# A change to a kernel

A Trainium2 kernel in raw Bass. Each change is traced through the code before it is run; then its result is given, and at the end why.

## The inputs

From the reference program:

~~~python
D_MODEL = 2048
BATCH = 1
SEQ = 256
DEPTH = 1
HEAD_DIM = 64
N_HEADS_TOTAL = D_MODEL // HEAD_DIM
N_HEADS_A = N_HEADS_TOTAL // 4
N_KV_A = N_HEADS_A // 4
N_HEADS_B = N_HEADS_TOTAL // 4
N_HEADS_C = N_HEADS_TOTAL // 2
BLOCK = 128
WINDOW_A = 128
DILATED_PAIRS = ((128, 1), (512, 4), (2048, 16))
N_BUCKETS = 32
T5_MAX_DIST = 2048
D_FF = 256 * (-(-(8 * D_MODEL // 3) // 256))
CONV_WIDTH = 3
EPS = 1e-6
NEG_INF = -1e30
A_Q = N_HEADS_A * HEAD_DIM
A_KV = N_KV_A * HEAD_DIM
B_W = N_HEADS_B * HEAD_DIM
C_W = N_HEADS_C * HEAD_DIM
IN_WIDTH = A_Q + 2 * A_KV + 3 * B_W + 3 * C_W
MIX_WIDTH = A_Q + B_W + C_W
DEPTH_2 = 2
GRID_W = 64
CTX_LEN = 256
N_MIXERS = 2
N_POOL_LAYERS = (DEPTH_2 + N_MIXERS - 1) // N_MIXERS
N_MLA_LAYERS = DEPTH_2 // N_MIXERS
POOL_WIDTH = D_MODEL
POOL_GROUPS = 4
POOL_GROUP_DIM = POOL_WIDTH // POOL_GROUPS
POOL_WINDOWS = (2, 4, 8, 16)
MLA_HEADS = 16
Q_LORA_RANK = 512
KV_LORA_RANK = 512
QK_NOPE_DIM = 128
QK_ROPE_DIM = 64
V_HEAD_DIM = 128
def setup_inputs(seed=0):
    out = dict(first_inputs(seed))
    for name, value in second_inputs(seed + 1).items():
        if name != "x":
            out[name + "_2"] = value
    return out
def setup_inputs(seed=0):
    import zlib
    import numpy as np
    out = dict(_drawn_inputs(seed))
    spreads = {}
    factors = {'a_q_gain': 6.169,
     'a_k_gain': 7.846,
     'a_sinks': 40.955,
     'c_q_gain': 4.794,
     'c_k_gain': 5.183,
     'mix_out_gain': 3.412,
     'ffn_norm': 4.783,
     'conv_b': 4.823,
     'ada_b_2': 35.284,
     'pool_b_grp_2': 64.0,
     'mla_q_norm_2': 34.713,
     'ctx_2': 2.82,
     'pre_norm_2': 5.004,
     'post_norm_2': 8.0,
     'pool_scale_2': 8.0,
     'mla_kv_norm_2': 8.0}
    for name, (base, spread) in spreads.items():
        noise = np.random.default_rng([zlib.crc32(name.encode()), seed]).standard_normal(out[name].shape)
        drawn = base * np.exp(spread * noise) if base else spread * noise
        out[name] = __import__('jax').numpy.asarray(drawn.astype(out[name].dtype))
    for name, factor in factors.items():
        out[name] = (out[name] * factor).astype(out[name].dtype)
    return out
~~~

## The kernel

This version passes the check below. Parts that the changes do not touch are left out, as marked.

~~~python
import math
from contextlib import ExitStack
import numpy as np
import concourse.bass as bass
from concourse import mybir
F32 = mybir.dt.float32
F32R = mybir.dt.float32r
ALU = mybir.AluOpType
ACT = mybir.ActivationFunctionType
AX_X = mybir.AxisListType.X
P = 128
KIB = 1024
D = 2048
KT = D // P
SEQ = 256
TT = SEQ // P
NT = 2 * TT
HD = 64
# ... lines 19 to 29 left out
N_TAB = HEADS_A + HEADS_C
EPS = 1e-6
NEG = -1e30
W = 512
W_IN = 448
RING = 4
CK_T = 2
CH = KT // CK_T
PAIR = 2
SHIFT_BUFS = 4
FREE = 1
Q_RANK, KV_RANK, NOPE, ROPE, VD, MLA_H = 512, 512, 128, 64, 128, 16
# ... lines 42 to 47 stand in the diff
MLA_SCALE = (NOPE + ROPE) ** -0.5
LAT, CTX = 0, 1
# ... lines 50 to 62 left out
POOL_OUT_ORDER = turn_order(2 * CH, evenly(2 * CH, 2 * CH))
PANEL_ORDER = turn_order(CH, [])
PLAIN_ORDER = turn_order(2 * CH, [])
# ... lines 66 to 74 left out
C_POOL_OUT = C_POOL + POOL_G // 2 * len(POOL_ORDER)
C_MLA = C_POOL_OUT + D // W // 2 * len(POOL_OUT_ORDER)
# ... lines 77 to 98 left out
V_CONV = [(0, 0), (1, 0), (2, 0)]
V_CONV_B = (3, 0)
V_ATTN, V_FFN, V_QN, V_KVN = (0, 88), (0, 104), (0, 120), (0, 124)
V_MIX, V_PRE0 = (1, 88), (1, 104)
V_PRE1, V_POST0 = (2, 88), (2, 104)
# ... lines 104 to 131 left out
    ident = np.concatenate([np.eye(P), -np.ones((P, P))], 1).astype(np.float32)
    before = np.where(i[:, None] < i[None, :], 0.0, NEG)
# ... lines 134 to 148 left out
    rope = np.stack([np.stack([cos, cos], 2), np.stack([-sin, sin], 2)], 1).reshape(TT, P, 2 * ROPE).transpose(1, 0, 2)
# ... lines 150 to 154 left out
        self.squared, self.mean, self.root, self.scaled, self.turned, self.shifted, self.hi_done, self.lo_done = (
            sem(f"norm_{name}") for name in self.NAMES)
        self.rows = self.means = self.scaled_rows = self.groups = self.shifts = 0
class Norm:
    def __init__(self, sig, src, xn, stats, hi, lo, nk, scale, shift=None, tmp=None, own_means=False, parts=None):
        self.src, self.xn, self.hi, self.lo, self.nk, self.scale, self.shift, self.tmp = src, xn, hi, lo, nk, scale, shift, tmp
        self.nt = len(src)
        self.parts = parts or [(0, self.nt)]
        self.per = 4 // self.nt if self.nt <= 4 else 1
        self.groups = nk // self.per
        self.ss, self.ms, self.rstd = stats
        self.squared, self.mean, self.root, self.scaled = sig.squared, sig.mean, sig.root, sig.scaled
        self.turned, self.shifted, self.hi_done, self.lo_done = sig.turned, sig.shifted, sig.hi_done, sig.lo_done
        self.rows0, self.means0, self.scaled0, self.groups0, self.groups_shifted0 = (
            sig.rows, sig.means, sig.scaled_rows, sig.groups, sig.shifts)
        self.all_groups = self.groups0 + self.groups
        if not own_means:
            sig.rows += self.nt
            sig.means += len(self.parts)
# ... lines 174 to 180 stand in the diff
        base = (nc.sbuf_base + 31) // 32 * 32
# ... lines 182 to 197 left out
        hi = keep("hi", [P, RING, CK_T, W], F32R)
        lo = keep("lo", [P, RING, CK_T, W], F32R)
        xres = keep("xres", [P, TT, D])
        ident2 = keep("ident2", [P, 2 * P])
        ident, negones = ident2[:, 0:P], ident2[:, P:2 * P]
        cols = keep("cols", [P, VEC_TILES * P])
        adat = keep("adat", [P, 2, 3 * KT, 2])
# ... lines 205 to 211 left out
        hscale = keep("hscale", [P, 2, KT])
# ... lines 213 to 221 left out
        bias = pl("bias", [P, N_TAB, SEQ])
# ... lines 223 to 255 left out
        xn4 = at(0)("xn4", [P, NT, D])
        pl = at(32)
        h4_hi = pl("h4_hi", [P, KT, NT * P], F32R)
        h4_lo = pl("h4_lo", [P, KT, NT * P], F32R)
# ... lines 260 to 264 left out
        shift_tmp = at(112)("shift_tmp", [P, SHIFT_BUFS, NT * P])
        y_hi = at(32)("y_hi", [P, KT, NT * P], F32R)
        y_lo = at(64)("y_lo", [P, KT, NT * P], F32R)
        ctx_res = at(0)("ctx_res", [P, TT, D])
        gate_rows = at(16)("gate_rows", [P, 2, D])
        yout = at(96)("yout", [P, NT, D])
        pl = at(64)
        proj_l = pl("proj_l", [P, TT, MLA_W])
        proj_c_at = pl.at
        proj_c = pl("proj_c", [P, TT, 2 * W_IN])
        k4_hi = at(0)("k4_hi", [P, KT, NT * P], F32R)
        k4_lo = at(32)("k4_lo", [P, KT, NT * P], F32R)
        xn4b = at(96)("xn4b", [P, NT, D])
        shift_tmpb = at(80)("shift_tmpb", [P, SHIFT_BUFS, NT * P])
# ... lines 279 to 283 left out
        rope = pl("rope", [P, TT, 2, ROPE])
        rot = pl.at
        kr = pl("kr", [P, NT, 2, P])
# ... lines 287 to 296 left out
        kr_hi = pl("kr_hi", [P, 2, NT * P], F32R)
# ... lines 298 to 314 left out
        ps = ctx.enter_context(nc.psum_tensor("ps", [P, 8, W], F32))
# ... lines 316 to 326 left out
        chunks_used = sem("chunks_used")
# ... lines 328 to 349 left out
        stats = lambda a, n: (ss[:, a:a + n], ms[:, a:a + n], rstd[:, a:a + n])
        norm_signals = NormSignals(sem)
        n_first = Norm(norm_signals, [xres[:, i, :] for i in range(TT)], xn_first, stats(0, TT), h_hi, h_lo, KT,
                       lambda k, s: col(V_ATTN, k))
        MIX = [(AQ, HEADS_A * HD, 0), (CQ, HEADS_C * HD, 1024), (BQ, HEADS_B * HD, 512)]
# ... lines 355 to 357 left out
        def load_panel(sp, c, slot0, w, col0, width, nk=KT):
            for j in range(nk // CK_T):
                load_chunk(sp, c + j, (slot0 + j) % RING, w[j * CK_T * P:(j + 1) * CK_T * P, bass.ds(col0, width)], width)
# ... lines 361 to 368 left out
        def his(act, first, i, step, a, b):
            for j in range(a, b):
                c = first + j
                if isinstance(i, int) and c + i * step >= N_CHUNKS:
                    continue
                if not is_ada(c):
                    split_hi(act, i * step + c, c % RING, i * (step // RING) + c // RING, ada_behind(c))
# ... lines 376 to 393 left out
        def los(dve, first, i, step, a, b, ada0=0, ada_step=0, slot=None):
            for j in range(a, b):
                c = first + j
                if isinstance(i, int) and c + i * step >= N_CHUNKS:
                    continue
                if is_ada(c):
                    m = STREAM[c][1]
                    n = i * ada_step + ada0 + m // CH
                    ada_chunk(dve, i * step + c, c % RING, i * (step // RING) + c // RING, n, m % CH,
                              m // CH % PAIR if slot is None else slot, n + 1 if slot is None else n + 2)
                else:
                    split_lo(dve, i * step + c, c % RING)
        def by_tokens(pe, c, slot, a_hi, a_lo, kt0, outs, width, first, last, ada=0):
# ... lines 407 to 413 left out
        def by_channels(pe, c, slot, a_hi, a_lo, kt0, bank0, first, last, ada=0):
# ... lines 415 to 421 left out
        def panel_by_tokens(pe, first, i, order, j0, a_hi, a_lo, outs, width, nk=KT, before=None):
            n = nk // CK_T
            for j in range(n):
                if before is not None:
                    before(j0 + j)
                at = first + place(order, j0 + j)
                by_tokens(pe, i * len(order) + at, at % RING, a_hi, a_lo, CK_T * j, outs, width, j == 0, j == n - 1, ada_behind(at))
# ... lines 429 to 437 left out
        def take_ada(dve, n, layer, bank, count=1):
# ... lines 439 to 443 left out
        def pair(half):
            return [(i, PAIR * half + i) for i in range(TT)]
        def used(n):
            return RING + n
        def norm_squares(act, n, wait, part=0, junk=None):
            tiles = [i for p in n.parts for i in range(*p)]
            for i in range(*n.parts[part]):
                wait(act, i)
                if tiles.index(i):
                    act.wait_ge(n.squared, n.rows0 + tiles.index(i))
                w = P * n.nk
                to = ps[:, 4:4 + (w + W - 1) // W, :].rearrange("p a b -> p (a b)")[:, 0:w] if junk is None else junk
                act.activation(to, n.src[i], ACT.Square, accum_out=n.ss[:, i:i + 1]).then_inc(n.squared, 1)
        def norm_mean(dve, n, part=0):
            sl = slice(*n.parts[part])
            dve.wait_ge(n.squared, n.rows0 + sum(b - a for a, b in n.parts[:part + 1]))
            dve.tensor_scalar(n.ms[:, sl], n.ss[:, sl], 1.0 / (P * n.nk), EPS, ALU.mult, ALU.add).then_inc(n.mean, 1)
        def norm_root(pool, n, part=0):
            sl = slice(*n.parts[part])
            pool.wait_ge(n.mean, n.means0 + part + 1)
            pool.tensor_tensor(n.rstd[:, sl], n.ms[:, sl], halves[:, sl], ALU.pow).then_inc(n.root, 1)
        def norm_apply(dve, n, part=0):
            dve.wait_ge(n.root, n.means0 + part + 1)
            for i in range(*n.parts[part]):
                dve.tensor_scalar(n.xn(i) if callable(n.xn) else n.xn[:, i, :], n.src[i], n.rstd[:, i:i + 1], None,
                                  ALU.mult).then_inc(n.scaled, 1)
        TURN_BANKS = 4
        def norm_turn(pe, n, first=0, end=None):
            for g in range(first, n.groups if end is None else end):
                if g == 0 and len(n.parts) > 1:
                    pe.wait_ge(n.scaled, n.scaled0 + n.nt)
                if g >= TURN_BANKS:
                    pe.wait_ge(n.lo_done, n.groups0 + g - TURN_BANKS + 1)
                for m in range(n.per):
                    for i in range(n.nt):
                        if g == 0 and m == 0 and len(n.parts) == 1:
                            pe.wait_ge(n.scaled, n.scaled0 + i + 1)
                        src = n.xn(i) if callable(n.xn) else n.xn[:, i, :]
                        k = g * n.per + m
# ... lines 483 to 494 stand in the diff
                yield g * n.per + m, ps[:, 4 + g % TURN_BANKS, m * w:(m + 1) * w]
        def norm_hi(act, n):
            for g in range(n.groups):
                if n.shift:
# ... lines 499 to 508 stand in the diff
                    for k, src in norm_parts(n, g):
                        ins = act.activation(n.hi[:, k, :], src, ACT.Identity, scale=n.scale(k, 0))
                    ins.then_inc(n.hi_done, 1)
        def norm_lo(dve, n):
            for g in range(n.groups):
                dve.wait_ge(n.turned, n.groups0 + g + 1)
                dve.wait_ge(n.hi_done, n.groups0 + g + 1)
                for k, src in norm_parts(n, g):
                    ins = dve.scalar_tensor_tensor(n.lo[:, k, :], src, n.scale(k, 0), n.hi[:, k, :].bitcast(F32),
# ... lines 518 to 533 stand in the diff
        n_ffn = Norm(norm_signals, [xres[:, i, :] for i in range(TT)], xn_ffn, stats(8, TT), h_hi, h_lo, KT,
# ... lines 535 to 559 left out
        ctx_loaded, poolm_loaded, ctx_again, rope_loaded = (
            sem(n) for n in ("ctx_loaded", "poolm_loaded", "ctx_again", "rope_loaded"))
# ... lines 562 to 568 left out
        yout_squared, yout_summed, yout_mean, yout_root, yout_added = (
            [sem(f"{n}{m}") for m in range(2)] for n in ("yout_squared", "yout_summed", "yout_mean", "yout_root", "yout_added"))
        mla_taken, mla_ctx_taken = sem("mla_taken"), sem("mla_ctx_taken")
        gate_silu5 = sem("gate_silu5")
        kr_cleared, kr_swapped, kr_staged, kr_turned, kr_hi_done, kr_lo_done = (
            sem(n) for n in ("kr_cleared", "kr_swapped", "kr_staged", "kr_turned", "kr_hi_done", "kr_lo_done"))
# ... lines 575 to 578 left out
            sem(n) for n in ("mscored", "mmax_ready", "mneg_ready", "mexp_done", "mrec_ready"))
# ... lines 580 to 590 stand in the diff
                    + [proj_c[:, i, Q_RANK - W_IN:KVC] for i in range(TT)])
        n_cq = Norm(norm_signals, cq_rows, lambda i: cq_rows[i], stats(4, TT), cq_hi, cq_lo, RT, lambda k, s: col(V_QN, k))
        n_ckv = Norm(norm_signals, ckv_rows, lambda i: ckv_rows[i], stats(8, NT), ckv_hi, ckv_lo, RT, lambda k, s: col(V_KVN, k))
        YOUT = [[yout[:, i, :] for i in range(NT)], [yout2[:, i, :] for i in range(TT)]]
        GATES = [[gate_rows[:, s, :] for s in range(2)], [gate_rows2[:, :]]]
        y_stats = [stats(0, NT), stats(4, TT)]
# ... lines 597 to 600 left out
        def _(sp):
# ... lines 602 to 617 left out
            sp.wait_ge(bias_stored, 2 * 16)
            sp.dma_start(bias[:, :, :], bass.AP(bias_rows.tensor, P - 1, [[3 * P - 1, P], [3 * P * P, N_TAB], [1, SEQ]]))\
              .then_inc(bias_loaded, 16)
            with sp.Fori(1, IN_W // W_IN // IN_PANELS) as i:
# ... lines 622 to 627 stand in the diff
# ... lines 628 to 630 left out
            n = FT // CK_T
# ... lines 632 to 637 stand in the diff
# ... lines 638 to 644 left out
# ... lines 645 to 652 stand in the diff
            with sp.Fori(0, D // W) as i:
                load_panel(sp, i * CH + C_MLA_OUT, 0, t["mla_w_out_2"][0], i * W, W)
            for i in range(TT):
                sp.wait_ge(yout_added[1], i + 1)
                sp.dma_start(out[0, i * P:(i + 1) * P, :], xres[:, i, :]).then_inc(out_stored, 16)
            sp.wait_ge(out_stored, 16 * TT)
        @block.gpsimd
        def _(pool):
# ... lines 661 to 666 stand in the diff
# ... lines 667 to 669 left out
                    pool.tensor_tensor(hss[:, :, some], hss[:, :, some], by_head(head_eps), ALU.add).then_inc(heads_mean, 1)
# ... lines 671 to 685 left out
# ... lines 686 to 692 stand in the diff
                pool.wait_ge(yout_mean[m], 1)
# ... lines 694 to 701 stand in the diff
        @block.scalar
        def _(act):
            for dst, src in ((ident2, "ident"), (stick, "stick"), (onehot, "onehot")):
                act.dma_start(dst[:], consts[src]).then_inc(consts_loaded, 16)
# ... lines 706 to 723 left out
            act.activation(csil[:, :, :].rearrange("p a b -> p (a b)"), cols_of(V_C, 2 * KT), ACT.Silu).then_inc(c_silu, 1)
# ... lines 725 to 727 left out
            for to, e, n in ((0, 0, HEADS_A), (HEADS_A, 1, HEADS_C)):
# ... lines 729 to 734 stand in the diff
                    his(act, C_IN, i, step, at + RING + (3 if q else 0), end + RING)
                    act.wait_ge(chunks_used, i * step + used(C_IN + end))
                    act.activation(proj[:, :, bass.ds((i * IN_PANELS + q) * W_IN, W_IN)], ps[:, 2 * (q % 2):2 * (q % 2) + 2, 0:W_IN],
                                   ACT.Copy).then_inc(proj_taken, 1)
                    n = i * IN_PANELS + q
                    act.wait_ge(proj_taken, n + PAIR + 1)
                    for tt in range(TT):
                        act.wait_ge(heads_squared, TT * n + tt + FREE)
                        for h in range(PANEL_HEADS):
                            ins = act.activation(squares[:, tt, h * HD:(h + 1) * HD], proj[:, tt, bass.ds(n * W_IN + h * HD, HD)],
                                                 ACT.Square, accum_out=hss[:, tt, bass.ds(n * PANEL_HEADS + h, 1)])
# ... lines 746 to 751 stand in the diff
                act.activation(qkt[:, h.slot, 0, :], ps[0:HD, h.slot, 0:SEQ], ACT.Identity,
                               scale=HD ** -0.5 if h.kind == "b" else gqk[:, int(h.kind == "c"):int(h.kind == "c") + 1])
                act.activation(qkt[:, h.slot, 1, :], ps[HD:2 * HD, h.slot, 0:SEQ], ACT.Identity).then_inc(qk_ready, 1)
# ... lines 755 to 795 left out
            for m in range(HEADS_B):
                act.wait_ge(b_exponent, m + PAIR + 1)
                act.activation(b_w[:, m, :], b_z[:, m, :], ACT.Exp).then_inc(b_weights, 1)
                if m == 1:
                    mix_squares(0, HEADS_A)
# ... lines 801 to 810 stand in the diff
                act.activation(ustage[:, which, :, :], ps[:, 2 * which:2 * which + 2, :], ACT.Copy).then_inc(u_staged[which], 1)
# ... lines 812 to 845 left out
# ... lines 846 to 851 stand in the diff
            norm_squares(act, n_pool, lambda e, i: None, 1)
# ... lines 853 to 897 left out
            with act.Fori(0, D // W // 2) as i:
                step = len(POOL_OUT_ORDER)
                for half in range(2):
                    at, end = (place(POOL_OUT_ORDER, (half + m) * CH) for m in range(2))
# ... lines 902 to 930 stand in the diff
                               ACT.Copy).then_inc(q_nope_ready, 1)
                his(act, C_HEADS, i, 4, ahead, ahead + 2)
                act.wait_ge(kn_summed, p + 1)
                act.activation(kn_hi[:, :, :], ps[:, 2:4, :], ACT.Copy).then_inc(kn_hi_done, 1)
# ... lines 935 to 943 left out
            def pair_out(p):
                act.wait_ge(om_turned, p + 1)
# ... lines 946 to 953 stand in the diff
# ... lines 954 to 964 left out
        def _(dve):
# ... lines 966 to 985 left out
            norm_mean(dve, n_first)
# ... lines 987 to 997 stand in the diff
# ... lines 998 to 1074 left out
            mix_mean((2,))
# ... lines 1076 to 1081 stand in the diff
                dve.tensor_tensor(v, ps[:, 2 * half:2 * half + 2, :], v, ALU.add).then_inc(done, 1)
            with dve.Fori(0, D // W // 2) as i:
                for half in range(2):
                    los(dve, C_OUT, i, 2 * CH, half * CH + RING, (half + 1) * CH + RING)
                    add_panel(attn_added, i * 2 * CH + used(C_OUT + (half + 1) * CH), half, i * 2 * W + half * W)
# ... lines 1087 to 1092 stand in the diff
                    vec = V_CONV[2 - back]
# ... lines 1094 to 1123 left out
            with dve.Fori(0, D // W // 2) as i:
# ... lines 1125 to 1130 left out
                take_ada(dve, i * 2 + ADA_DOWN, 0, 5)
# ... lines 1132 to 1137 stand in the diff
                dve.tensor_tensor(v, v, cols_of(V_ADA_B[layer], 3 * KT).unsqueeze(2).to_broadcast([P, 3 * KT, 2]), ALU.add)\
                   .then_inc(ada_biased, 1)
                dve.wait_ge(ada_biased, layer + 1)
                for s in range(2):
                    dve.scalar_tensor_tensor(hscale[:, s, :], adat[:, layer, KT:2 * KT, s], 1.0, cols_of(pre, KT),
                                             ALU.add, ALU.mult).then_inc(scales_ready, 1)
# ... lines 1144 to 1147 left out
            def yout_gated(m, n, bank0):
                nt = len(YOUT[m])
                for tok in range(nt):
                    dve.wait_ge(yout_squared[m], n * nt + tok + 1)
# ... lines 1152 to 1169 stand in the diff
                norm_apply(dve, n_pool, part)
# ... lines 1171 to 1205 left out
            with dve.Fori(0, D // W // 2) as i:
# ... lines 1207 to 1210 left out
                los(dve, C_POOL_OUT, i, step, mid, step + 2, ADA_POOL_OUT, 2)
# ... lines 1212 to 1239 stand in the diff
            for i in range(TT):
# ... lines 1241 to 1244 left out
                dve.tensor_tensor(kr[:, i, 0, 0:ROPE], proj_l[:, i, GATE0 - ROPE:GATE0], rope[:, i, 0, :], ALU.mult).then_inc(kr_swapped, 1)
                dve.wait_ge(kr_swapped, 3 * i + 3)
                for h in (1, 0):
                    dve.tensor_tensor(kr[:, i, h, h * ROPE:(h + 1) * ROPE], kr[:, i, 0, 0:ROPE],
# ... lines 1249 to 1256 stand in the diff
                    x3 = ps[:, tt, 0:2 * QH].rearrange("p (h e) -> p h e", h=2)[:, :, NOPE:]
# ... lines 1258 to 1332 left out
            dve.wait_ge(gates_loaded, 16 * 3)
# ... lines 1334 to 1340 stand in the diff
            for s in (ada_turned, qk_turned, scored, p_turned, pv_done, b_summed):
# ... lines 1342 to 1346 left out
            mm.then_inc(vecs_turned, 1)
            pe.wait_ge(table_loaded, 32)
# ... lines 1349 to 1354 stand in the diff
                    if peeled and j < CH:
# ... lines 1356 to 1361 left out
                    panel_by_tokens(pe, C_IN, i, IN_ORDER, q * CH, h_hi, h_lo, pair(q % 2), W_IN, before=before)
# ... lines 1363 to 1368 stand in the diff
                for i in range(TT):
                    mm = pe.transpose(ps[:, h.slot, i * P:(i + 1) * P], stage[:, h.slot, i, :, :].rearrange("p a b -> p (a b)"), ident)
                mm.then_inc(qk_turned, 1)
# ... lines 1372 to 1418 left out
                stick_sum(m)
# ... lines 1420 to 1429 stand in the diff
                for m in range(4):
                    for tok in range(TT):
                        mm = pe.transpose(turned_u(m)[:, tok * P:(tok + 1) * P], ustage[:, which, tok, m * P:(m + 1) * P], ident)
                mm.then_inc(u_turned[which], 1)
# ... lines 1434 to 1455 left out
            with pe.Fori(0, D // W // 2) as i:
# ... lines 1457 to 1462 left out
                            turn_ada(pe, i * 2 + ADA_DOWN + m, (m,), 5)
# ... lines 1464 to 1469 stand in the diff
                n, step = i * 2 + e, len(POOL_ORDER)
# ... lines 1471 to 1505 left out
            def pool_out_turn(i, peeled):
# ... lines 1507 to 1516 left out
                for half in range(2):
                    if half and peeled:
                        pe.wait_ge(gates_out, 1)
                    pe.wait_ge(yout_taken[0], i * 2 + half + 1)
                    if half == 0:
                        pe.wait_ge(ada_taken, FREE + i * 2 + ADA_POOL_OUT)
                    panel_by_tokens(pe, C_POOL_OUT, i, POOL_OUT_ORDER, half * CH, y_hi, y_lo, [(n, 4 * half + n) for n in range(NT)], W,
# ... lines 1524 to 1545 stand in the diff
# ... lines 1546 to 1590 left out
            def pair_rows(p, ms):
                pe.wait_ge(v_ready, FREE + p + 1)
                for m in ms:
# ... lines 1594 to 1597 left out
                    mm.then_inc(mout_done, 1)
            def pair_columns(p):
                pe.wait_ge(om_ready, p * 4 + 4)
# ... lines 1601 to 1613 stand in the diff
# ... lines 1614 to 1646 left out
    consts = {name: nc.inline_tensor(a, name=f"const_{name}").ap() for name, a in shape_constants().items()}
# ... lines 1648 to 1651 left out
~~~

## The check

Each version is built for the chip and then run in the instruction-level simulator with its race detector on. The run must end, and the outputs must be finite and agree with the reference within bounds. A version can fail by a data race, a semaphore race, a deadlock, NaN or inf, wrong values, a read of memory that it has not written, or a refusal by the build. The simulator fills memory that was never written with NaN and refuses most reads of bytes that still belong to an earlier tile.

## Change 1, to the kernel above

~~~diff
--- before.py
+++ after.py
@@ -42,6 +42,7 @@
 RT = Q_RANK // P
 MLA_W = Q_RANK + KV_RANK + ROPE + D
 QH = NOPE + ROPE
+MLA_ORDER = [0, 3, 1, 2, 4, 5, 6]
 PAIRS = MLA_H // 2
 POOL_G, POOL_WINDOWS = 4, (2, 4, 8, 16)
 GRID_W = 64
@@ -174,7 +175,7 @@
         sig.scaled_rows += self.nt
         sig.groups += self.groups
         sig.shifts += self.groups if shift else 0
-def two_block_kernel(nc, t, out, consts):
+def two_block_kernel(nc, t, out, consts, STOP=99):
     ctx = ExitStack()
     with ctx:
         sem = lambda name: ctx.enter_context(nc.semaphore(name))
@@ -483,12 +484,13 @@
                         mm = pe.transpose(ps[:, 4 + g % TURN_BANKS, (m * n.nt + i) * P:(m * n.nt + i + 1) * P],
                                           src[:, k * P:(k + 1) * P], ident)
                 mm.then_inc(n.turned, 1)
-        def norm_ahead(pe, n, j):
+        def norm_ahead(pe, n, j, needed=True):
             each = -(-(n.groups - TURN_BANKS) // (RING - 1))
             end = lambda j: min(TURN_BANKS + j * each, n.groups)
             if j < RING:
                 norm_turn(pe, n, end(j - 1) if j else 0, end(j))
-            pe.wait_ge(n.lo_done, n.groups0 + -(-(j + 1) * CK_T // n.per))
+            if needed:
+                pe.wait_ge(n.lo_done, n.groups0 + -(-(j + 1) * CK_T // n.per))
         def norm_parts(n, g):
             w = n.nt * P
             for m in range(n.per):
@@ -499,10 +501,12 @@
                     act.wait_ge(n.turned, n.groups0 + g + 1)
                     if g >= SHIFT_BUFS:
                         act.wait_ge(n.lo_done, n.groups0 + g - SHIFT_BUFS + 1)
-                    for s in range(n.nt // TT):
-                        sl = slice(s * SEQ, (s + 1) * SEQ)
-                        ins = act.activation(n.tmp[:, g % SHIFT_BUFS, sl], ps[:, 4 + g % TURN_BANKS, sl], ACT.Identity,
-                                             scale=n.scale(g, s), bias=n.shift(g, s))
+                    for m in range(n.per):
+                        for s in range(n.nt // TT):
+                            sl = slice((m * n.nt + s * TT) * P, (m * n.nt + (s + 1) * TT) * P)
+                            k = g * n.per + m
+                            ins = act.activation(n.tmp[:, g % SHIFT_BUFS, sl], ps[:, 4 + g % TURN_BANKS, sl], ACT.Identity,
+                                                 scale=n.scale(k, s), bias=n.shift(k, s))
                     ins.then_inc(n.shifted, 1)
                 else:
                     act.wait_ge(n.turned, n.groups0 + g + 1)
@@ -518,16 +522,17 @@
                                                    ALU.mult, ALU.subtract)
                 ins.then_inc(n.lo_done, 1)
         def norm_shift_split(dve, n):
+            copy = lambda g: n.tmp[:, g % SHIFT_BUFS, :].rearrange("p (m n) -> p m n", m=n.per)
+            part = lambda v, g: v[:, g * n.per:(g + 1) * n.per, :]
             def high(g):
                 dve.wait_ge(n.shifted, n.groups_shifted0 + g + 1)
-                dve.tensor_copy(n.hi[:, g, :], n.tmp[:, g % SHIFT_BUFS, :]).then_inc(n.hi_done, 1)
+                dve.tensor_copy(part(n.hi, g), copy(g)).then_inc(n.hi_done, 1)
             high(0)
             for g in range(n.groups):
                 if g + 1 < n.groups:
                     high(g + 1)
                 dve.wait_ge(n.hi_done, n.groups0 + g + 1)
-                dve.tensor_tensor(n.lo[:, g, :], n.tmp[:, g % SHIFT_BUFS, :], n.hi[:, g, :].bitcast(F32), ALU.subtract)\
-                   .then_inc(n.lo_done, 1)
+                dve.tensor_tensor(part(n.lo, g), copy(g), part(n.hi, g).bitcast(F32), ALU.subtract).then_inc(n.lo_done, 1)
         m_squared, m_mean, m_root = sem("mix_groups_squared"), sem("mix_groups_mean"), sem("mix_groups_root")
         n_mix = Norm(norm_signals, [xn_mix[:, i, :] for i in range(TT)], xn_mix, stats(2, 6), h_hi, h_lo, KT,
                      lambda k, s: col(V_MIX, k), own_means=True)
@@ -580,11 +585,14 @@
         mp_turned, mpt_ready, mout_done, om_ready, om_turned, om_hi_done, om_lo_done = (
             sem(n) for n in ("mp_turned", "mpt_ready", "mout_done", "om_ready", "om_turned", "om_hi_done", "om_lo_done"))
         out_stored = sem("out_stored")
-        def modulated(layer, ctx_rows, xn, k_hi, k_lo, tmp, parts):
-            return Norm(norm_signals, [xres[:, i, :] for i in range(TT)] + ctx_rows, xn, stats(0, NT), k_hi, k_lo, KT,
-                        lambda k, s: hscale[:, s, k:k + 1], lambda k, s: adat[:, layer, k, s:s + 1], tmp, parts=parts)
-        n_pool = modulated(0, [xn4[:, i, :] for i in range(TT, NT)], xn4, h4_hi, h4_lo, shift_tmp, [(TT, NT), (0, TT)])
-        n_mla = modulated(1, [ctx_res[:, i, :] for i in range(TT)], xn4b, k4_hi, k4_lo, shift_tmpb, [(0, TT), (TT, NT)])
+        n_pool = Norm(norm_signals, [xres[:, i, :] for i in range(TT)] + [xn4[:, i, :] for i in range(TT, NT)], xn4, stats(0, NT),
+                      h4_hi, h4_lo, KT, lambda k, s: hscale[:, s, k:k + 1], lambda k, s: adat[:, 0, k, s:s + 1], shift_tmp,
+                      parts=[(TT, NT), (0, TT)])
+        n_mla, n_mla_ctx = (
+            Norm(norm_signals, src, lambda i, s=s: xn4b[:, s * TT + i, :], stats(s * TT, TT), k4_hi[:, :, s * SEQ:(s + 1) * SEQ],
+                 k4_lo[:, :, s * SEQ:(s + 1) * SEQ], KT, lambda k, _, s=s: hscale[:, s, k:k + 1],
+                 lambda k, _, s=s: adat[:, 1, k, s:s + 1], shift_tmpb)
+            for s, src in ((LAT, [xres[:, i, :] for i in range(TT)]), (CTX, [yout[:, i, :] for i in range(TT, NT)])))
         KVC = Q_RANK + KV_RANK - W_IN
         cq_rows = [proj_l[:, i, 0:Q_RANK] for i in range(TT)]
         ckv_rows = ([proj_l[:, i, Q_RANK:Q_RANK + KV_RANK] for i in range(TT)]
@@ -622,6 +630,8 @@
                 first_panels(i)
             with sp.Fori(0, D // W // 2) as i:
                 load_turn(C_OUT, i, PLAIN_ORDER, lambda j: rows(t["w_out"][0], j % CH, i * 2 * W + j // CH * W, W))
+            if STOP <= 2:
+                return
             load_panel(sp, C_UP, 0, t["w_up"][0], 0, W)
             with sp.Fori(0, UP_TURNS) as i:
                 load_turn(C_UP_LOOP, i, UP_ORDER,
@@ -632,6 +642,8 @@
             with sp.Fori(0, D // W // 2) as i:
                 load_turn(C_DOWN, i, DOWN_ORDER, lambda j: rows(t["w_down"][0], j % n, i * 2 * W + j // n * W, W),
                           (0, (i * 2 + ADA_DOWN) * W))
+            if STOP <= 3:
+                return
             def pool_weights(i, j):
                 g, m = i * 2 + j // POOL_W, j % POOL_W
                 if m < CH:
@@ -645,8 +657,8 @@
             with sp.Fori(0, D // W // 2) as i:
                 load_turn(C_POOL_OUT, i, POOL_OUT_ORDER, lambda j: rows(t["pool_w_out_2"][0], j % CH, i * 2 * W + j // CH * W, W),
                           (1, (i * 2 + ADA_POOL_OUT - ADA_PANELS) * W))
-            with sp.Fori(0, MLA_W // W_IN) as i:
-                load_panel(sp, i * CH + C_MLA, 0, t["mla_w_in_2"][0], i * W_IN, W_IN)
+            for p, n in enumerate(MLA_ORDER):
+                load_panel(sp, C_MLA + p * CH, 0, t["mla_w_in_2"][0], n * W_IN, W_IN)
             with sp.Fori(0, MLA_H // 2) as i:
                 load_panel(sp, i * 4 + C_HEADS, 0, t["mla_w_uq_2"][0], i * 2 * QH, 2 * QH, RT)
                 load_panel(sp, i * 4 + C_HEADS + 2, 2, t["mla_w_ukv_2"][0], i * W, W, RT)
@@ -661,6 +673,8 @@
             pool.memset(vec_rows[:, :, :], 0.0).then_inc(vecs_cleared, 1)
             pool.wait_ge(consts_set, 4)
             norm_root(pool, n_first)
+            if STOP <= 1:
+                return
             by_head = lambda c: c[:, :].rearrange("p (t h) -> p t h", t=TT)
             with pool.Fori(0, IN_W // W_IN // IN_PANELS) as i:
                 for q in range(IN_PANELS):
@@ -686,7 +700,11 @@
             for m, sl in enumerate((slice(0, 2 * TT), slice(2 * TT, 3 * TT))):
                 pool.wait_ge(m_mean, m + 1)
                 pool.tensor_tensor(n_mix.rstd[:, sl], n_mix.ms[:, sl], halves[:, sl], ALU.pow).then_inc(m_root, 1)
+            if STOP <= 2:
+                return
             norm_root(pool, n_ffn)
+            if STOP <= 4:
+                return
             for part in range(2):
                 norm_root(pool, n_pool, part)
             def yout_roots(m):
@@ -694,8 +712,8 @@
                 _, mean, root = y_stats[m]
                 pool.tensor_tensor(root, mean, halves[:, 0:len(YOUT[m])], ALU.pow).then_inc(yout_root[m], 1)
             yout_roots(0)
-            for part in range(2):
-                norm_root(pool, n_mla, part)
+            norm_root(pool, n_mla)
+            norm_root(pool, n_mla_ctx)
             norm_root(pool, n_cq)
             norm_root(pool, n_ckv)
             yout_roots(1)
@@ -729,6 +747,8 @@
                 act.dma_start(bias_rows[to:to + n, :, :], ext[0:n, e, :].unsqueeze(1).to_broadcast([n, P, 3 * P]))\
                    .then_inc(bias_stored, 16)
             norm_hi(act, n_first)
+            if STOP <= 0:
+                return
             with act.Fori(0, IN_W // W_IN // IN_PANELS) as i:
                 for q in range(IN_PANELS):
                     step, at, end = len(IN_ORDER), place(IN_ORDER, q * CH), place(IN_ORDER, (q + 1) * CH)
@@ -746,6 +766,8 @@
                         ins.then_inc(heads_squared, 1)
                         if tt == 0 and q < IN_PANELS - 1:
                             his(act, C_IN, i, step, end + RING, end + RING + 3)
+            if STOP <= 1:
+                return
             def turned(h):
                 act.wait_ge(qk_turned, h.n + PAIR + 1)
                 act.wait_ge(scored, h.n + 1)
@@ -801,10 +823,14 @@
                     mix_squares(1, N_SOFT)
             mix_squares(2, N_HEADS)
             norm_hi(act, n_mix)
+            if STOP <= 2:
+                return
             with act.Fori(0, D // W // 2) as i:
                 his(act, C_OUT, i, 2 * CH, RING, RING + 2 * CH)
             norm_squares(act, n_ffn, lambda e, i: e.wait_ge(attn_added, PAIR + D // W))
             norm_hi(act, n_ffn)
+            if STOP <= 3:
+                return
             def stage_u(n, which, used_chunks):
                 act.wait_ge(chunks_used, used_chunks)
                 act.wait_ge(g_lo_done, FREE + n) if which == 0 else act.wait_ge(gated, FREE + n)
@@ -846,6 +872,8 @@
             act.dma_start(xn4[:, TT:, :], t["ctx_2"][0].rearrange("(t p) d -> p t d", p=P)).then_inc(ctx_loaded, 16)
             with act.Fori(0, D // W // 2) as i:
                 his(act, C_DOWN, i, len(DOWN_ORDER), RING, RING + len(DOWN_ORDER))
+            if STOP <= 4:
+                return
             norm_squares(act, n_pool, lambda e, i: e.wait_ge(ctx_loaded, 16), 0, xn4[:, 0, :])
             act.wait_ge(ffn_added, PAIR + D // W)
             act.dma_start(poolm[:, :, :, :], consts["pool"]).then_inc(poolm_loaded, 16)
@@ -902,29 +930,41 @@
                     his(act, C_POOL_OUT, i, step, at + RING, end + RING)
                     act.wait_ge(chunks_used, i * step + used(C_POOL_OUT + end))
                     yout_squares(0, i * 2 + half, 4 * half)
-            for part in range(2):
-                norm_squares(act, n_mla, lambda e, i: e.wait_ge(yout_added[0], i + 1), part)
+            norm_squares(act, n_mla, lambda e, i: e.wait_ge(yout_added[0], i + 1))
             act.wait_ge(scales_ready, 4)
             norm_hi(act, n_mla)
-            act.dma_start(rope[:, :, :, :].rearrange("p t a e -> p t (a e)"), consts["rope"]).then_inc(rope_loaded, 16)
-            def take_mla(n, first, half, i=0, step=0):
-                act.wait_ge(chunks_used, i * step + used(C_MLA + (first + 1) * CH))
-                act.activation(proj_l[:, :, bass.ds(n * W_IN, W_IN)], ps[:, 2 * half:2 * half + 2, 0:W_IN], ACT.Copy)\
+            def mla_his(p, a, b):
+                his(act, C_MLA + p * CH, 0, 0, RING + a, RING + b)
+            for p, n in enumerate(MLA_ORDER):
+                if p == 1:
+                    norm_hi(act, n_mla_ctx)
+                    act.dma_start(rope[:, :, :, :].rearrange("p t a e -> p t (a e)"), consts["rope"]).then_inc(rope_loaded, 16)
+                if p == 5:
+                    mla_his(p, 0, 2)
+                    norm_hi(act, n_cq)
+                    mla_his(p, 2, 5)
+                    norm_hi(act, n_ckv)
+                    mla_his(p, 5, CH)
+                else:
+                    mla_his(p, 0, RING)
+                    if p == 0:
+                        act.wait_ge(n_mla.lo_done, n_mla.all_groups)
+                        norm_squares(act, n_mla_ctx, lambda e, i: e.wait_ge(yout_added[0], NT))
+                    if p == 4:
+                        norm_squares(act, n_cq, lambda e, i: e.wait_ge(mla_ctx_taken, 2))
+                        act.wait_ge(n_cq.squared, n_cq.rows0 + TT)
+                        norm_squares(act, n_ckv, lambda e, i: None)
+                    if p == 6:
+                        act.wait_ge(kr_turned, 1)
+                        act.activation(kr_hi[:, :, :], ps[:, 4:6, :], ACT.Copy).then_inc(kr_hi_done, 1)
+                    mla_his(p, RING, CH)
+                act.wait_ge(chunks_used, used(C_MLA + (p + 1) * CH))
+                if p == 1:
+                    act.wait_ge(n_mla_ctx.lo_done, n_mla_ctx.all_groups)
+                act.activation(proj_l[:, :, n * W_IN:(n + 1) * W_IN], ps[:, 2 * (p % 2):2 * (p % 2) + 2, 0:W_IN], ACT.Copy)\
                    .then_inc(mla_taken, 1)
-            for n in range(3):
-                his(act, C_MLA + n * CH, 0, 0, RING, RING + CH)
-                take_mla(n, n, n % 2)
-                if n == 1:
+                if p == 2:
                     gates_to_dram(1)
-            with act.Fori(0, 2) as i:
-                for e in range(2):
-                    his(act, C_MLA + (3 + e) * CH, i, 2 * CH, RING, RING + CH)
-                    take_mla(i * 2 + 3 + e, 3 + e, (3 + e) % 2, i, 2 * CH)
-            norm_squares(act, n_cq, lambda e, i: e.wait_ge(mla_ctx_taken, 2))
-            act.wait_ge(n_cq.squared, n_cq.rows0 + TT)
-            norm_squares(act, n_ckv, lambda e, i: None)
-            norm_hi(act, n_cq)
-            norm_hi(act, n_ckv)
             def pair_values(p, ahead, i=0):
                 act.wait_ge(chunks_used, p * 4 + used(C_HEADS + 2))
                 act.activation(q_nope[:, :, :, :], ps[:, 0:2, 0:2 * QH].rearrange("p t (h e) -> p t h e", h=2)[:, :, :, 0:NOPE],
@@ -946,8 +986,7 @@
                 act.activation(om_hi[:, bass.ds(p * 2, 2), :].rearrange("p a b -> p (a b)"), ps[:, 7, :], ACT.Copy)\
                    .then_inc(om_hi_done, 1)
             pair_values(0, RING)
-            act.wait_ge(kr_turned, 1)
-            act.activation(kr_hi[:, :, :], ps[:, 4:6, :], ACT.Copy).then_inc(kr_hi_done, 1)
+            act.wait_ge(mla_taken, PAIR + len(MLA_ORDER))
             for i in range(TT):
                 act.activation(proj_l[:, i, GATE0:], proj_l[:, i, GATE0:], ACT.Silu).then_inc(gate_silu5, 1)
             with act.Fori(0, PAIRS - 1) as i:
@@ -987,11 +1026,15 @@
             norm_apply(dve, n_first)
             los(dve, C_IN, 0, 0, 0, RING)
             norm_lo(dve, n_first)
+            if STOP <= 0:
+                return
             dve.wait_ge(c_silu, 1)
             with dve.Fori(0, IN_W // W_IN // IN_PANELS) as i:
                 order = IN_ORDER
                 los(dve, C_IN, i, len(order), RING, len(order) + RING, 0, 1, 0)
                 take_ada(dve, i, 0, 5)
+            if STOP <= 1:
+                return
             dve.wait_ge(heads_root, IN_W // W_IN)
             for c0, n in ((AQ, HEADS_A + KV_A), (CQ, 2 * HEADS_C)):
                 for i in range(TT):
@@ -1076,6 +1119,8 @@
             dve.wait_ge(m_root, 2)
             mix_scale(2)
             norm_lo(dve, n_mix)
+            if STOP <= 2:
+                return
             def add_panel(done, c, half, col0):
                 dve.wait_ge(chunks_used, c)
                 v = xres[:, :, bass.ds(col0, W)]
@@ -1087,6 +1132,8 @@
             norm_mean(dve, n_ffn)
             norm_apply(dve, n_ffn)
             norm_lo(dve, n_ffn)
+            if STOP <= 3:
+                return
             def older_taps(i, which):
                 dve.wait_ge(tap2[which], i + 1)
                 for back in (1, 2):
@@ -1132,6 +1179,8 @@
                 los(dve, C_DOWN, i, len(order), mid, len(order) + RING, ADA_DOWN, 2)
                 take_ada(dve, i * 2 + ADA_DOWN + 1, 0, 5)
                 add_panel(ffn_added, i * len(order) + used(C_DOWN + len(order)), 1, i * 2 * W + W)
+            if STOP <= 4:
+                return
             def scales(layer, pre):
                 v = adat[:, layer, :, :]
                 dve.wait_ge(ada_taken, FREE + (layer + 1) * ADA_PANELS)
@@ -1152,18 +1201,18 @@
                     ins = dve.tensor_tensor(YOUT[m][tok][:, bass.ds(n * W, W)], ps[:, bank0 + tok, :],
                                             GATES[m][tok // TT][:, bass.ds(n * W, W)], ALU.mult)
                 ins.then_inc(yout_taken[m], 1)
-            def yout_join(m, targets):
+            def yout_mean_square(m):
                 total, mean, root = y_stats[m]
                 nt = len(YOUT[m])
                 dve.wait_ge(yout_squared[m], nt * (D // W))
                 dve.reduce_sum(total, yout_sums[:, 0:nt, :], AX_X).then_inc(yout_summed[m], 1)
                 dve.wait_ge(yout_summed[m], 1)
                 dve.tensor_scalar(mean, total, 1.0 / D, EPS, ALU.mult, ALU.add).then_inc(yout_mean[m], 1)
+            def yout_join(m, i, to, residual):
                 dve.wait_ge(yout_taken[m], PAIR + D // W)
                 dve.wait_ge(yout_root[m], 1)
-                for i, v in enumerate(YOUT[m]):
-                    dve.scalar_tensor_tensor(targets[i], v, root[:, i:i + 1], targets[i], ALU.mult, ALU.add)\
-                       .then_inc(yout_added[m], 1)
+                dve.scalar_tensor_tensor(to, YOUT[m][i], y_stats[m][2][:, i:i + 1], residual, ALU.mult, ALU.add)\
+                   .then_inc(yout_added[m], 1)
             scales(0, V_PRE0)
             for part in range(2):
                 norm_mean(dve, n_pool, part)
@@ -1212,28 +1261,44 @@
                 take_ada(dve, i * 2 + ADA_POOL_OUT, 1, 0, PAIR)
                 los(dve, C_POOL_OUT, i, step, step + 2, step + RING)
                 yout_gated(0, i * 2 + 1, 4)
+            yout_mean_square(0)
+            scales(1, V_PRE1)
+            for i in range(TT):
+                yout_join(0, i, xres[:, i, :], xres[:, i, :])
             dve.wait_ge(ctx_again, 16)
-            yout_join(0, [xres[:, i, :] for i in range(TT)] + [ctx_res[:, i, :] for i in range(TT)])
-            scales(1, V_PRE1)
-            for part in range(2):
-                norm_mean(dve, n_mla, part)
-                norm_apply(dve, n_mla, part)
+            yout_join(0, TT, yout[:, TT, :], ctx_res[:, 0, :])
+            norm_mean(dve, n_mla)
+            yout_join(0, TT + 1, yout[:, TT + 1, :], ctx_res[:, 1, :])
+            norm_apply(dve, n_mla)
             norm_shift_split(dve, n_mla)
+            def mla_los(p, a, b):
+                los(dve, C_MLA + p * CH, 0, 0, RING + a, RING + b)
+            mla_los(0, 0, RING)
+            norm_mean(dve, n_mla_ctx)
+            norm_apply(dve, n_mla_ctx)
+            mla_los(0, RING, CH)
+            norm_shift_split(dve, n_mla_ctx)
             gate_gains(1, V_POST1)
-            for n in range(3):
-                los(dve, C_MLA + n * CH, 0, 0, RING, RING + CH)
-                if n:
-                    dve.wait_ge(chunks_used, used(C_MLA + (n + 1) * CH))
-                    dve.tensor_copy(proj_c[:, :, (n - 1) * W_IN:n * W_IN], ps[:, 2 + 2 * n:4 + 2 * n, 0:W_IN])\
-                       .then_inc(mla_ctx_taken, 1)
-            with dve.Fori(0, 2) as i:
-                los(dve, C_MLA + 3 * CH, i, 2 * CH, RING, RING + 2 * CH)
             dve.memset(kr[:, :, :, :], 0.0).then_inc(kr_cleared, 1)
+            mla_los(1, 0, CH)
+            for p in (2, 3):
+                mla_los(p, 0, CH)
+                n = MLA_ORDER[p]
+                dve.wait_ge(chunks_used, used(C_MLA + (p + 1) * CH))
+                dve.tensor_copy(proj_c[:, :, (n - 1) * W_IN:n * W_IN], ps[:, 2 + 2 * n:4 + 2 * n, 0:W_IN])\
+                   .then_inc(mla_ctx_taken, 1)
+            mla_los(4, 0, RING)
             norm_mean(dve, n_cq)
             norm_mean(dve, n_ckv)
             norm_apply(dve, n_cq)
             norm_apply(dve, n_ckv)
-            dve.wait_ge(mla_taken, PAIR + MLA_W // W_IN)
+            mla_los(4, RING, CH)
+            mla_los(5, 0, 2)
+            norm_lo(dve, n_cq)
+            mla_los(5, 2, 5)
+            norm_lo(dve, n_ckv)
+            mla_los(5, 5, CH)
+            dve.wait_ge(mla_taken, PAIR + 4)
             dve.wait_ge(rope_loaded, 16)
             dve.wait_ge(mla_ctx_taken, 2)
             dve.wait_ge(kr_cleared, 1)
@@ -1249,8 +1314,7 @@
                                       kr_t[:, i, :, :, :].rearrange("p r h n -> p (r h n)"), ALU.add).then_inc(kr_staged, 1)
                 for h in range(2):
                     dve.tensor_copy(kr[:, TT + i, h, h * ROPE:(h + 1) * ROPE], proj_c[:, i, KVC:KVC + ROPE]).then_inc(kr_staged, 1)
-            norm_lo(dve, n_cq)
-            norm_lo(dve, n_ckv)
+            mla_los(6, 0, CH)
             def pair_rope(p):
                 dve.wait_ge(q_nope_ready, p + 1)
                 for tt in range(TT):
@@ -1334,7 +1398,9 @@
             for n in range(D // W):
                 los(dve, C_MLA_OUT + n * CH, 0, 0, RING, RING + CH)
                 yout_gated(1, n, 2 * (n % 2))
-            yout_join(1, [xres[:, i, :] for i in range(TT)])
+            yout_mean_square(1)
+            for i in range(TT):
+                yout_join(1, i, xres[:, i, :], xres[:, i, :])
         @block.tensor
         def _(pe):
             pe.sem_inc(chunks_used, RING)
@@ -1349,6 +1415,8 @@
             pe.wait_ge(consts_set, 4)
             pe.matmul(ps[0:HEADS_A, 2, 0:384], table[:, 0:HEADS_A], onehot[:, 0, :], start=True, stop=True)
             pe.matmul(ps[0:HEADS_C, 3, 0:384], table[:, HEADS_A:N_TAB], onehot[:, 1, :], start=True, stop=True).then_inc(ext_done, 1)
+            if STOP <= 0:
+                return
             pe.wait_ge(ext_ready, 2)
             def in_turn(i, peeled=False):
                 def before(j):
@@ -1363,6 +1431,8 @@
             in_turn(0, True)
             with pe.Fori(1, IN_TURNS) as i:
                 in_turn(i)
+            if STOP <= 1:
+                return
             def turn_qk(h):
                 pe.wait_ge(staged, h.n * 2 + 2)
                 pe.wait_ge(qk_ready, h.n + 1)
@@ -1420,10 +1490,14 @@
             for m in range(HEADS_B):
                 pe.wait_ge(b_weights, m + 1)
                 head_out(head(N_SOFT + m), b_w[:, m, :])
+            if STOP <= 2:
+                return
             for n in range(D // W):
                 pe.wait_ge(attn_added, n + 1)
                 panel_by_tokens(pe, C_OUT + n * CH, 0, PLAIN_ORDER, 0, h_hi, h_lo, pair(n % 2), W,
                                 before=lambda j: norm_ahead(pe, n_mix, j) if n == 0 else None)
+            if STOP <= 3:
+                return
             def turn_u(i, which):
                 pe.wait_ge(u_staged[which], FREE + i + 1)
                 pe.wait_ge(taps[1 - which], FREE + i * 2 + 2 * which)
@@ -1464,6 +1538,8 @@
                 for half in range(2):
                     pe.wait_ge(ffn_added, i * 2 + half + 1)
                     panel_by_tokens(pe, C_DOWN, i, DOWN_ORDER, half * n, g_hi, g_lo, pair(half), W, FT, before=ada_before)
+            if STOP <= 4:
+                return
             pe.wait_ge(poolm_loaded, 16)
             streams = [(i, i) for i in range(NT)]
             def pool_group(i, e):
@@ -1524,22 +1600,33 @@
                                     before=before)
             for i in range(D // W // 2):
                 pool_out_turn(i, i == 0)
-            for n in range(3):
-                pe.wait_ge(mla_taken, n + 1)
+            def mla_ahead(p, j):
+                if p == 0:
+                    norm_ahead(pe, n_mla, j)
+                if p == 1:
+                    norm_ahead(pe, n_mla_ctx, j, False)
+                if (p, j) == (5, 2):
+                    norm_turn(pe, n_cq)
+                if (p, j) == (5, 5):
+                    pe.wait_ge(n_cq.lo_done, n_cq.all_groups)
+                    norm_turn(pe, n_ckv)
+                if (p, j) == (6, RING):
+                    pe.wait_ge(n_ckv.lo_done, n_ckv.all_groups)
+                    pe.wait_ge(kr_staged, 2 * NT)
+                    for h in range(2):
+                        for i in range(NT):
+                            mm = pe.transpose(ps[:, 4 + h, i * P:(i + 1) * P], kr[:, i, h, :], ident)
+                    mm.then_inc(kr_turned, 1)
+            for p, n in enumerate(MLA_ORDER):
+                pe.wait_ge(mla_taken, p + 1)
                 if n == 1:
+                    pe.wait_ge(n_mla_ctx.lo_done, n_mla_ctx.all_groups)
                     turn_gates(1, 7)
                 if n == 2:
                     pe.wait_ge(gates_out, 2)
-                ctx_too = [(TT + i, 2 + 2 * n + i) for i in range(TT)] if n else []
-                panel_by_tokens(pe, C_MLA + n * CH, 0, PLAIN_ORDER, 0, k4_hi, k4_lo, pair(n % 2) + ctx_too, W_IN,
-                                before=lambda j: norm_ahead(pe, n_mla, j) if n == 0 else None)
-            with pe.Fori(0, 2) as i:
-                for e in range(2):
-                    pe.wait_ge(mla_taken, i * 2 + 4 + e)
-                    panel_by_tokens(pe, C_MLA + 3 * CH, i, PLAIN_ORDER, e * CH, k4_hi, k4_lo, pair((3 + e) % 2), W_IN)
-            norm_turn(pe, n_cq)
-            pe.wait_ge(n_cq.lo_done, n_cq.all_groups)
-            norm_turn(pe, n_ckv)
+                ctx_too = [(TT + i, 2 + 2 * n + i) for i in range(TT)] if n in (1, 2) else []
+                panel_by_tokens(pe, C_MLA + p * CH, 0, PLAIN_ORDER, 0, k4_hi, k4_lo, pair(p % 2) + ctx_too, W_IN,
+                                before=lambda j: mla_ahead(p, j))
             def pair_queries(p, first, i):
                 pe.wait_ge(q_lo_done, FREE + p)
                 panel_by_tokens(pe, first, i, HEADS_ORDER, 0, cq_hi, cq_lo, pair(0), 2 * QH, RT)
@@ -1601,13 +1688,8 @@
                 for m in range(4):
                     mm = pe.transpose(ps[:, 7, m * P:(m + 1) * P], om[:, m, :], ident)
                 mm.then_inc(om_turned, 1)
+            pe.wait_ge(mla_taken, PAIR + len(MLA_ORDER))
             pair_queries(0, C_HEADS, 0)
-            pe.wait_ge(n_ckv.lo_done, n_ckv.all_groups)
-            pe.wait_ge(kr_staged, 2 * NT)
-            for h in range(2):
-                for i in range(NT):
-                    mm = pe.transpose(ps[:, 4 + h, i * P:(i + 1) * P], kr[:, i, h, :], ident)
-            mm.then_inc(kr_turned, 1)
             pair_keys(0, 0)
             pair_keys(0, 1)
             pair_turn(0)
~~~

### Trace

1. Hunks in order.
- `MLA_ORDER = [0, 3, 1, 2, 4, 5, 6]`, and a `STOP=99` parameter with early returns.
- `norm_ahead` gains `needed`.
- `norm_hi` and `norm_shift_split` handle `n.per` tiles per group.
- The four-tile `n_mla` becomes `n_mla` and `n_mla_ctx`, on halves of `k4_hi`/`k4_lo` and `stats(0,2)`/`stats(2,2)`.
- sp loads panels in `MLA_ORDER`; pool takes the two roots in turn.
- act, dve and pe interleave the seven panels with ctx, cq, ckv and kr work in PSUM banks 4 to 7.
- `yout_join` splits into `yout_mean_square` and single joins; ctx sums land in `yout[:, TT..]`.

2. `STOP`. Every test is `STOP <= 0` up to `STOP <= 4`, and the default is 99, so no return is taken.

3. Index arithmetic. For `n_mla`, nt=2, per=4//2=2, groups=16//2=8. `norm_turn` writes columns `(m * n.nt + i) * P`. `norm_hi` uses `slice((m * n.nt + s * TT) * P, ...)` with s=0: 0..256 for m=0 and 256..512 for m=1, with k=2g+m. `copy(g)` views 512 as 2x256, and `part(n.hi, g)` is two rows of a 256-wide view. For `n_pool`, per=1 and k=g, the old form. Shapes agree.

4. `norm_ahead` for p=0. each=ceil((8-4)/3)=2; ends are 4, 6, 8, 8. The wait is `groups0 + ceil((j+1)*2/2)` = groups0+j+1, and chunk j covers k=2j, 2j+1, exactly group j. At j=1 group 4 waits for `lo_done` groups0+1. Chunks 0..3 were split ahead, so PE reaches j=2 without further splits and DVE can finish all eight groups before `mla_los(0, 0, RING)`. No cycle.

5. Does `xn4b` damage `yout`? Both are `at(96)` with [P,NT,D], so tile i coincides. `norm_apply(dve, n_mla)` overwrites tiles 0 and 1. The joins that read them come before the `n_mla` squares (`yout_added[0], i + 1`), which feed mean and root, so the waits in `norm_mean` and `norm_apply` cover them. Tiles 2 and 3 are written by the ctx joins. The ctx squares wait for `yout_added[0]` NT=4, then `norm_apply` scales them in place after its root.

6. Stats. `y_stats[0]` is columns 0..4. `norm_mean(n_mla)` sits between the two ctx joins but touches only columns 0..2, while those joins read root columns 2 and 3. Writes to 2..4 wait on squares that need all four joins. Disjoint, then ordered.

7. `k4_hi` at 0 covers `ctx_res` at 0. The last `ctx_res` read is the TT+1 join, before `norm_apply(n_mla)` on DVE. The first `high(0)` waits for `shifted`, which follows `turned` and those later `scaled` increments. DVE is strict FIFO by the Trainium skill's TensorE page, so the read precedes the overwrite.

8. Ctx squares go to banks 4..7. At p=0 act first has `act.wait_ge(n_mla.lo_done, n_mla.all_groups)`, so turns and their readers are finished. PE's ctx turns wait for `scaled`, after those squares. `shift_tmpb` reuse for g<4 has no wait of its own, but the same `lo_done` wait covers it.

9. `proj_l` against `shift_tmpb`. `proj_l` at 64 KiB has rows of 3136*4=12544 bytes; tile 1 starts at 65536+12544=78080. Panel n=0 ends at 78080+1792=79872, below 81920, so p=0 may be taken while the temporaries live. Panel n=3 writes 83456..85248, inside them, and `if p == 1: act.wait_ge(n_mla_ctx.lo_done, ...)` closes that. `proj_c` starts at 90624, above the temporaries' end of 90112.

10. p=1. act runs `norm_hi(act, n_mla_ctx)` before its splits. PE needs chunks 0 and 1 of p=1 to reach j=2, and `mla_his(0, RING, CH)` with `mla_los(0, RING, CH)` made chunks 0..3 of p=1. The panel reads only the latent columns; DVE writes the other half. At n==1 (p=2) PE waits for ctx `lo_done` before the ctx columns and bank 7.

11. p=2 and p=3. ctx outputs take banks 4,5 and 6,7. PE waits for `gates_out` 2 at p=3; act sends the gates after taking p=2, which needs only p=2's chunks. DVE copies each after its panel's `chunks_used`. `mla_taken` >= p+1 with the initial 2 means panel p-2 has been taken, matching the two bank pairs.

12. p=4. cq squares use bank 4 after `mla_ctx_taken` 2. Are the rows written? cq needs n=0,1 (p=0,2) and ckv needs n=1,2 (p=2,3). The `proj_l` rows were taken earlier on act, and the `proj_c` rows were copied by DVE, which the `mla_ctx_taken` 2 wait covers; the `n_cq.squared` wait, behind the p=3 take on the FIFO engine, precedes the ckv reads. PE uses banks 0,1 meanwhile.

13. p=5. At (5,2) PE turns cq into banks 4,5; act and dve have split the 0..2 part first. At (5,5) PE waits for cq `lo_done`, then turns ckv into 4..7; parts 2..5 needed only j=2,3,4. No cycle.

14. p=6. DVE builds kr after `mla_taken` PAIR+4; the rotary columns 1024..1088 lie in n=2, taken at p=3. PE waits at (6,4) for ckv `lo_done` and `kr_staged` 8, both before `mla_los(6, ...)`. act waits for `kr_turned` after splitting chunks 4..7. PE passes j=0..3 on chunks split in p=5, so kr turns and all move on.

15. Removed waits. `pair_queries(0)` reuses banks 0,1; the new `pe.wait_ge(mla_taken, PAIR + len(MLA_ORDER))` covers p=6. cq and ckv `lo_done` are waited for inside p=5 and p=6. act waits for 9 before Silu over the gate columns.

16. Could early `cq_hi` or `ckv_hi` writes hit `k4`, still read in p=5 and p=6? Their addresses are left out. `rope` and `kr` were already written during the panels, so that region lies off `k4`, but lines 287 to 296 are not visible.

17. Forecast: a pass. The riskiest new access is the panel takes into `proj_l` over `shift_tmpb`, closed by the p==1 `lo_done` wait. What remains open is the hidden placement of the cq and ckv buffers, where an overlap would be a data race.

Verdict before the run: it passes the check (chance of passing: 77 in 100).

### Result

The version passed the check.

## Why change 1 passed

A near version failed with a data race:

~~~text
PsumBankConflict: PSUM bank conflict (core 0): Activation READ(ps) and the earlier PE WRITE(ps) both use PSUM bank 0, partitions 0-31, and nothing orders them: the earlier instruction is PE instruction #9083 and engine Activation is only synchronized with PE instructions through #9074.
Prior Instruction I-18211 :  PE Matmult out=[dt.float32@ps_set:[[4096, 128], [1, 384]]] in=[dt.float32r@hi_50_set+512:[[4096, 128], [1, 384]], dt.float32r@cq_lo_119_set+256:[[1024, 128], [1, 128]]] start_tensor_calc=False stop_tensor_calc=False tile_size=(128, 128) tile_position=(0, 0) 
[cut]
~~~

From that version to this one:

~~~diff
--- before.py
+++ after.py
@@ -1689,4 +1689,5 @@
                     mm = pe.transpose(ps[:, 7, m * P:(m + 1) * P], om[:, m, :], ident)
                 mm.then_inc(om_turned, 1)
+            pe.wait_ge(mla_taken, PAIR + len(MLA_ORDER))
             pair_queries(0, C_HEADS, 0)
             pair_keys(0, 0)
~~~

The easiest place to break is the handover from the last projection panel to the first head pair. Panel p=6 accumulates in `pair(p % 2)`, which is banks 0 and 1, and the scalar engine empties it with the copy that ends in `.then_inc(mla_taken, 1)`. `pair_queries(0, C_HEADS, 0)` then writes `pair(0)`, the same two banks. Its own `pe.wait_ge(q_lo_done, FREE + p)` is on another semaphore, not on the one that this copy raises.

The new `pe.wait_ge(mla_taken, PAIR + len(MLA_ORDER))` waits for 2 + 7 = 9, the count after all seven takes.

The near version differs by that line alone. Its message names an Activation read of `ps` bank 0 and an earlier PE matmul, on `cq_lo_119_set` with 384 = 2 × 192 output columns, so a `pair_queries` product. The reader was synchronised only through PE #9074, the write is #9083. The reading instruction is not printed; the p=6 take is the likely one.

Before the change, `pe.wait_ge(n_cq.lo_done, n_cq.all_groups)` gave this order: the cq split followed every take. The cq work now runs in p=5, so that wait no longer implies the p=6 take. By the Trainium skill's PSUM page, two engines on one bank and quadrant at once collide.

On a chip. No chip run of this version is shown, and a pass in the simulator leaves that open.

The trace in hindsight. The forecast was right. Step 15 decided it: "`pair_queries(0)` reuses banks 0,1" and the new wait "covers p=6". The closing step instead named the `proj_l` takes over `shift_tmpb` as the riskiest; that place is also closed, but the near run points to the bank handover. No step that decides the forecast is false, but step 16 says too much: before the change only `rope` was written during the panels, while `dve.memset(kr[:, :, :, :], 0.0)` came after the `los` loop of the last panels. The starting value 2 of `mla_taken` in step 11 rests on a left-out line. Step 16 could only guess the cq and ckv placement, because those lines are left out, and the pass settles that doubt for the simulator only. No second fault was named.

To carry over. When work that used to follow a loop is moved inside it, find which wait after the loop had also ordered the last PSUM read before the next matmul into those banks, and check that a wait that covers that read, such as one on its own semaphore, replaces it.
